# A change to a kernel

A Trainium2 kernel in Tile. Each change is traced through the code before it is run; then its result is given, and at the end why.

## The inputs

From the reference program:

~~~python
D_MODEL = 1024
BATCH = 1
SEQ = 1024
DEPTH = 1
DEC_BATCH = 8
DEC_SEQ = 4
PAST_LEN = 1024
PAGE_SIZE = 128
MIX_WIDTH = D_MODEL
ATTN_WIDTH = MIX_WIDTH // 2
CONV_WIDTH = MIX_WIDTH - ATTN_WIDTH
HEAD_DIM = 64
N_DIFF_HEADS = ATTN_WIDTH // (2 * HEAD_DIM)
CONV_KERNEL = 31
D_FF = ((8 * D_MODEL // 3 + 127) // 128) * 128
FFN_KERNEL = 3
Q_BLOCK = 128
LN_EPS = 1e-5
ALPHA = (2 * DEPTH) ** 0.25
BETA = (8 * DEPTH) ** -0.25
IN_COLS = 3 * ATTN_WIDTH + 2 * CONV_WIDTH
kernel_name = 'hymba_diffattn_conformer_convffn_deepnorm_step'
_first_inputs = setup_inputs
_narrow_inputs = setup_inputs
~~~

The reference program's inputs, by name, type and shape:

~~~text
x_prompt: float32 [1, 1024, 1024]
x_sample: float32 [8, 4, 1024]
c_prompt: float32 [1, 1024]
c_sample: float32 [8, 1024]
cache_k: float32 [1, 80, 128, 8, 64]
cache_v: float32 [1, 80, 128, 4, 128]
page_table: int32 [8, 8]
state_conv: float32 [1, 8, 30, 512]
state_ffn: float32 [1, 8, 2, 5632]
ln_emb_g: float32 [1024]
ln_emb_b: float32 [1024]
w_ada: float32 [1, 1024, 6144]
b_ada: float32 [1, 6144]
w_in: float32 [1, 1024, 2560]
lambda_q1: float32 [1, 64]
lambda_k1: float32 [1, 64]
lambda_q2: float32 [1, 64]
lambda_k2: float32 [1, 64]
subln_g: float32 [1, 128]
conv_w: float32 [1, 31, 512]
conv_b: float32 [1, 512]
conv_ln_g: float32 [1, 512]
conv_ln_b: float32 [1, 512]
w_out: float32 [1, 1024, 1024]
ln1_g: float32 [1, 1024]
ln1_b: float32 [1, 1024]
w_up: float32 [1, 1024, 5632]
ffn_conv_w: float32 [1, 3, 5632]
ffn_conv_b: float32 [1, 5632]
w_down: float32 [1, 2816, 1024]
ln2_g: float32 [1, 1024]
ln2_b: float32 [1, 1024]
~~~

## The kernel

This version passes the check below. Parts that the changes do not touch are left out, as marked.

~~~python
import math
from contextlib import ExitStack, nullcontext
import numpy as np
import concourse.bass as bass
import concourse.tile as tile
from concourse import mybir
from concourse.bass import ds
F32 = mybir.dt.float32
F32R = mybir.dt.float32r
I32 = mybir.dt.int32
AF = mybir.ActivationFunctionType
ALU = mybir.AluOpType
AX = mybir.AxisListType
D = 1024
KD = D // 128
SEQ = 1024
# ... lines 17 to 19 left out
T = SEQ + NS
NCH = 3
CH = T // NCH
PAST = 1024
NPG = PAST // 128
NPHYS = 80
H = 4
HD = 64
AW = 512
CW = 512
CK = 31
# ... lines 31 to 40 stand in the diff
ALPHA = 2.0 ** 0.25
EPS = 1e-5
LINIT = 0.8 - 0.6 * math.exp(-0.3 * 0)
SLOPES = [2.0 ** (-2 * (h + 1)) for h in range(H)]
MASKED = -1.0e30
TOK = (0, 128, CH - 128)
PRM = {}
_n = 0
for _name, _w in (("lne_g", 8), ("lne_b", 8), ("b_ada", 48), ("conv_w", 4 * CK), ("conv_b", 4), ("cln_g", 4),
# ... lines 50 to 54 left out
def prompt_cols(c):
    return CH if c < NCH - 1 else CH - NS
def body(tc, nc, io):
    ex = ExitStack()
    with ex:
        cpool = ex.enter_context(tc.tile_pool(name="const", bufs=1))
        wpool = ex.enter_context(tc.tile_pool(name="wring", bufs=3, side="right"))
        dpool = ex.enter_context(tc.tile_pool(name="dram", bufs=1, space=bass.MemoryType.DRAM))
        psA = ex.enter_context(tc.tile_pool(name="psA", bufs=2, space=bass.MemoryType.PSUM))
        psB = ex.enter_context(tc.tile_pool(name="psB", bufs=4, space=bass.MemoryType.PSUM))
        def tA():
            return psA.tile([128, 2, 512], F32, tag="A", name="psa")
        def tB():
            return psB.tile([128, 1, 512], F32, tag="B", name="psb")
        cst = cpool.tile([128, 288], F32, name="cst")
        nc.sync.dma_start(cst, io["cst"])
        ident = cst[:, 0:128]
        row_sl, row_nsl, row_a, row_b = (cst[:, 284 + i:285 + i] for i in range(4))
        csil = cpool.tile([128, KD, 32], F32, name="csil")
        nc.sync.dma_start(csil, io["cT"])
        prm = cpool.tile([128, NPRM], F32, name="prm")
        nc.sync.dma_start(prm, io["prm"])
# ... lines 77 to 83 left out
        eps = cpool.tile([128, 1], F32, name="eps")
        nc.vector.memset(eps, EPS)
        mod = cpool.tile([128, 48, 9], F32, name="mod")
        alph = cpool.tile([128, 32], F32, name="alph")
        G1 = cpool.tile([128, 8, 9], F32, name="G1")
        B1 = cpool.tile([128, 8, 9], F32, name="B1")
# ... lines 90 to 92 left out
        nc.sync.dma_start(pts, io["pt"])
# ... lines 94 to 96 left out
        kdram = dpool.tile([H, 2, 128, SEQ], F32, name="kdram")
        qdram = dpool.tile([H, 2, 128, SEQ], F32, name="qdram")
        xnd = dpool.tile([NCH, 128, KD, CH], F32, name="xnd")
        nc.vector.tensor_scalar(alph[:, 0:16], P("lne_g", 0, 16), ALPHA, None, op0=ALU.mult)
        nc.vector.tensor_scalar(alph[:, 16:32], P("ln1_g", 0, 16), ALPHA, None, op0=ALU.mult)
        wsrc = []
        for w, i in ORDER:
            wsrc += [io["w_in"][m] for m in ((16 + i, 12 + i) if w == "g" else (4 * "qkv".index(w) + i, ))]
        wsrc += [io["w_out"][m] for c in range(NCH) for m in range(KD)]
        for f0 in range(0, KF, FG):
# ... lines 107 to 113 stand in the diff
        ordered = [True]
        def prefetch_w(n):
            while len(wsrc) > hold[0] and len(wpos[1]) < n:
                st = wpool.tile([128, KD, 128], F32, tag="wst", name="wst", bufs=2)
                load(st, wsrc.pop(0))
                hi = wpool.tile([128, KD, 128], F32R, tag="whi", name="whi")
                lo = wpool.tile([128, KD, 128], F32R, tag="wlo", name="wlo")
                nc.scalar.copy(hi, st)
                nc.gpsimd.tensor_tensor(lo, st, hi.bitcast(F32), op=ALU.subtract)
                wpos[1].append((hi, lo))
        def next_w(ahead=WAHEAD):
            prefetch_w(1)
# ... lines 126 to 137 stand in the diff
            return ps
        def rstd(pool, var, shape):
            y = pool.tile(shape, F32, tag="rs_y", name="rs_y", bufs=1)
            nc.scalar.activation(y, var, AF.Abs_reciprocal_sqrt, bias=eps[:, 0:1])
            t = pool.tile(shape, F32, tag="rs_t", name="rs_t", bufs=1)
            nc.vector.scalar_tensor_tensor(t, var, EPS, y, op0=ALU.add, op1=ALU.mult)
            nc.vector.scalar_tensor_tensor(t, t, -0.5, y, op0=ALU.mult, op1=ALU.mult)
            nc.vector.scalar_tensor_tensor(y, t, 1.5, y, op0=ALU.add, op1=ALU.mult)
            return y
        def presum(pool, src, w, to, eng=None):
# ... lines 148 to 152 left out
            eng.tensor_tensor(s, src[:, 0:w, :], src[:, w:2 * w, :], op=ALU.add)
            while w > to:
                w //= 2
                eng.tensor_tensor(s[:, 0:w, :], s[:, 0:w, :], s[:, w:2 * w, :], op=ALU.add)
            return s
        def colsum(s, n, ones, bank=None):
            ps = (bank or tB)()
# ... lines 160 to 162 left out
        def norm_steps(pool, x, sq, nk, ones, to, tom=None):
# ... lines 164 to 167 left out
            def s2():
                mean = colsum(st["s"], tom, ones)
                nc.vector.tensor_tensor(x, x, mean[:, 0:1, :CH].to_broadcast([128, nk, CH]), op=ALU.subtract)
# ... lines 171 to 181 left out
        def newton(v, h, y):
            nc.vector.tensor_scalar(h.bitcast(I32), v.bitcast(I32), 1, None, op0=ALU.logical_shift_right)
            nc.vector.tensor_scalar(y.bitcast(I32), h.bitcast(I32), -1, 0x5f3759df, op0=ALU.mult, op1=ALU.add)
            for _ in range(3):
                nc.vector.scalar_tensor_tensor(h, y, -0.5, y, op0=ALU.mult, op1=ALU.mult)
                nc.vector.tensor_tensor(h, h, v, op=ALU.mult)
                nc.vector.scalar_tensor_tensor(y, h, 1.5, y, op0=ALU.add, op1=ALU.mult)
        def split(eng, hi, lo, x):
            nc.scalar.copy(hi, x)
            eng.tensor_tensor(lo, x, hi.bitcast(F32), op=ALU.subtract)
        def token_norm(pool, parts, outs):
            n = len(parts)
            mv = pool.tile([128, 2, 3], F32, tag="mv", name="mv")
            t = pool.tile([128, 4, 3], F32, tag="mt", name="mt")
            for j, x in enumerate(parts):
                bn = pool.tile([128, 2, 6], F32, tag="bn", name="bn")
# ... lines 198 to 206 stand in the diff
        def modulate(pool, c, xhat, G, B, hh, hl, ds_=range(KD), eng=None):
            npc = prompt_cols(c)
            for d in ds_:
                hf = pool.tile([128, CH], F32, tag="hf", name="hf", bufs=4)
                nc.vector.tensor_scalar(hf[:, :npc], xhat[:, d, :npc], G[:, d, 0:1], B[:, d, 0:1],
                                        op0=ALU.mult, op1=ALU.add)
                if npc < CH:
                    o = hf[:, npc:].rearrange("p (s q) -> p s q", q=QS)
                    i = xhat[:, d, npc:].rearrange("p (s q) -> p s q", q=QS)
                    nc.vector.tensor_tensor(o, i, G[:, d, 1:9].unsqueeze(2).to_broadcast([128, NSEQ, QS]), op=ALU.mult)
                    nc.vector.tensor_tensor(o, o, B[:, d, 1:9].unsqueeze(2).to_broadcast([128, NSEQ, QS]), op=ALU.add)
                nc.scalar.copy(hh[:, d, :], hf)
                (eng or nc.vector).tensor_tensor(hl[:, d, :], hf, hh[:, d, :].bitcast(F32), op=ALU.subtract)
        def affine(x, o):
            for d in range(KD):
                nc.gpsimd.tensor_scalar(x[:, d, :], x[:, d, :], alph[:, o + d:o + 1 + d], alph[:, o + 8 + d:o + 9 + d],
                                        op0=ALU.mult, op1=ALU.add)
        def load(dst, src):
            ins = nc.sync.dma_start(dst, src)
            if ordered[0]:
                tc.keep_in_program_order(ins)
        def ada_load(pool, b, bufs):
            wa = pool.tile([128, KD, 128], F32, tag="wada", name="wada", bufs=bufs)
            load(wa, io["w_ada"][b])
            return b, wa
        def ada_mm(pool, b, wa):
            ps = tA()
            for k in range(KD):
                g = k % 4
                nc.tensor.matmul(ps[32 * g:32 * g + 32, 0, :128], lhsT=csil[:, k, :], rhs=wa[:, k, :],
                                 start=(k < 4), stop=(k >= 4))
            sb = pool.tile([128, 128], F32, tag="adasb", name="adasb", bufs=3)
            nc.scalar.copy(sb, ps[:, 0, :128])
            return b, sb
        def ada_out(b, sb):
            pt = tB()
            nc.tensor.transpose(pt[:, 0, :128], sb, ident)
            m = mod[:, b, :]
            nc.vector.tensor_reduce(
                m, pt[:, 0, :128].rearrange("p (g r) -> p r g", g=4)[:, 0:9, :], axis=AX.X, op=ALU.add)
            nc.vector.tensor_scalar(m, m, P("b_ada", b), None, op0=ALU.add)
        def mod_coef(Gt, Bt, shift, g, b, d, n=1):
            sc = mod[:, shift + 8 + d:shift + 8 + d + n, :]
            for t, v in ((Gt, g), (Bt, b)):
                nc.vector.scalar_tensor_tensor(t[:, d:d + n, :], sc, 1.0,
                                               P(v, d, n).unsqueeze(2).to_broadcast([128, n, 9]),
                                               op0=ALU.add, op1=ALU.mult)
            nc.vector.tensor_tensor(Bt[:, d:d + n, :], Bt[:, d:d + n, :], mod[:, shift + d:shift + d + n, :], op=ALU.add)
# ... lines 255 to 263 left out
        hpool = pb.enter_context(tc.tile_pool(name="hp", bufs=1, side="right", reuse_waits="tile"))
        hh = [hpool.tile([128, KD, CH], F32R, name=f"hh{c}") for c in range(NCH)]
        hl = [hpool.tile([128, KD, CH], F32R, name=f"hl{c}") for c in range(NCH)]
        gpool = pb.enter_context(tc.tile_pool(name="gp", bufs=2, side="right", reuse_waits="tile"))
        fill = []
        def conv_tap(t, u, j):
            wj = P("conv_w", t * CK + j)
            acc, src = cv[:, t, :SEQ], u[:, j:j + SEQ]
            if j == 0:
                nc.vector.tensor_scalar(acc, src, wj, P("conv_b", t), op0=ALU.mult, op1=ALU.add)
            else:
                nc.vector.scalar_tensor_tensor(acc, src, wj, acc, op0=ALU.mult, op1=ALU.add)
        def conv_samples(t, us):
            w = P("conv_w", t * CK, CK).unsqueeze(1).to_broadcast([128, NSEQ, CK])
            pr = bpool.tile([128, QS, NSEQ, CK], F32, tag="qklo", name="pr", bufs=1)
            for q in range(QS):
                nc.gpsimd.tensor_tensor(pr[:, q], us[:, :, q:q + CK], w, op=ALU.mult)
# ... lines 281 to 302 stand in the diff
                if npc < CH:
                    nc.vector.tensor_tensor(us[:, :, CK - 1:], ps[:, 0, npc:CH].rearrange("p (s q) -> p s q", q=QS),
                                            sig[:, c, npc:].rearrange("p (s q) -> p s q", q=QS), op=ALU.mult)
                    nc.sync.dma_start(io["convT"][t][:, 0, :], u[:, SEQ:])
# ... lines 307 to 313 stand in the diff
            nc.scalar.activation(csil, csil, AF.Silu)
            xs = [pa.tile([128, KD, CH], F32, name=f"x{c}", bufs=1) for c in range(NCH)]
            raw = {}
            def load_x(c, i):
                n = 3 * c + i
                if 3 <= n < 7:
                    t = V[:, 2 * (n - 3):2 * (n - 3) + 2, :]
                else:
                    t = pa.tile([128, 2, 512], F32, tag="xr", name="xr", bufs=3)
                r0 = c * CH + TOK[i]
                load(t, io["x"][r0:r0 + 128, :].rearrange("t (i w) -> t i w", i=2))
                raw[c, i] = t
            def norm_x(c):
                t = [raw[c, i] for i in range(3)]
# ... lines 328 to 353 stand in the diff
                    load_ada()
                    cur = ada_mm(pa, *loaded.pop(0))
# ... lines 356 to 389 stand in the diff
        p1 = ExitStack()
        cvpool = p1.enter_context(tc.tile_pool(name="cvp", bufs=1, reuse_waits="tile"))
        cv = cvpool.tile([128, 4, T], F32, name="cv")
        tab = cvpool.tile([128, SEQ + 128], F32, tag="tab", name="tab")
        nc.sync.dma_start(tab, io["tab"])
        ntab = cvpool.tile([128, 60], F32, name="ntab")
        nc.sync.dma_start(ntab, io["ntab"])
# ... lines 397 to 400 left out
        bpool = b1.enter_context(tc.tile_pool(name="bp", bufs=2, reuse_waits="tile"))
        lq = cv[:, 0, :4 * HD].rearrange("p (i d) -> p i d", i=4)
        nc.sync.dma_start(lq, io["lamb"])
        for i in range(2):
            nc.vector.tensor_tensor(lq[:, 2 * i, :], lq[:, 2 * i, :], lq[:, 2 * i + 1, :], op=ALU.mult)
            nc.vector.tensor_reduce(lam[:, i:i + 1], lq[:, 2 * i, :], axis=AX.X, op=ALU.add)
        nc.scalar.activation(lam[:, 0:2], lam[:, 0:2], AF.Exp)
        nc.vector.tensor_tensor(lam[:, 2:3], lam[:, 1:2], lam[:, 0:1], op=ALU.subtract)
        nc.vector.tensor_scalar(lam[:, 2:3], lam[:, 2:3], -LINIT, None, op0=ALU.add)
        nlam, crow = lam[:, 2:3], lam[:, 3:4]
        nc.vector.scalar_tensor_tensor(crow, nlam, row_b, row_a, op0=ALU.mult, op1=ALU.add)
        ada, owed = [iter(range(16, 48)), None], [0.0]
        def unit(n):
            prev, ada[1] = ada[1], None
            b = next(ada[0], None)
            if prev:
                ada_out(*prev)
            if b is not None:
                ada[1] = ada_mm(bpool, *ada_load(bpool, b, 2))
            owed[0] = owed[0] + n if fill else 0.0
            while fill and owed[0] > 0:
                cost, f = fill.pop(0)
                owed[0] -= cost
                f()
        def proj(which, h, pool, st_args):
            w = {}
            def step(c):
                if c == 0:
                    w["w"] = next_w()
                    w["st"] = pool.tile([128, NCH, CH], F32, **st_args)
                st = w["st"].rearrange("p c t -> p (c t)")
                ps = gemm8(w["w"], hh[c], hl[c])
# ... lines 433 to 437 left out
                if c == NCH - 1:
                    fin(st)
            def fin(st):
                if which != "q":
                    nc.sync.dma_start(io[which + "T"][h], st)
                if which != "v":
                    hi = bpool.tile([128, SEQ], F32R, tag="qkhi", name="qkhi", bufs=1)
                    lo = bpool.tile([128, SEQ], F32R, tag="qklo", name="qklo", bufs=1)
                    nc.scalar.copy(hi, st[:, :SEQ])
                    nc.gpsimd.tensor_tensor(lo, st[:, :SEQ], hi.bitcast(F32), op=ALU.subtract)
# ... lines 448 to 450 left out
                if which == "k":
                    nc.vector.tensor_copy(kn[:, h, :], st[:, SEQ:])
                if which == "q":
                    for i in range(2):
                        nc.vector.tensor_copy(qb[64 * i:64 * i + 64, h, :, QS * i:QS * i + QS],
                                              st[64 * i:64 * i + 64, SEQ:].rearrange("p (s q) -> p s q", q=QS))
                if which == "v":
                    for kt4 in range(2):
                        ps = tB()
                        for j in range(4):
                            kt = kt4 * 4 + j
                            nc.tensor.transpose(ps[:, 0, j * 128:(j + 1) * 128], st[:, kt * 128:(kt + 1) * 128], ident)
                        nc.scalar.copy(V[:, kt4 * 4:kt4 * 4 + 4, h * 128:(h + 1) * 128],
                                       ps[:, 0, :].rearrange("p (j e) -> p j e", j=4))
                    ps = tB()
                    nc.tensor.transpose(ps[:NS, 0, :128], st[:, SEQ:], ident)
                    nc.scalar.copy(Vn[:, h * 128:(h + 1) * 128], ps[:NS, 0, :128])
# ... lines 468 to 475 stand in the diff
            def s1():
                total(x[:, 0:2, :], x[:, 2:4, :])
            def s2():
                mean = colsum(a, 1, ones_c, tA)
                nc.vector.tensor_tensor(x, x, mean[:, 0:1, :CH].to_broadcast([128, 4, CH]), op=ALU.subtract)
                nc.scalar.activation(a, x[:, 0:2, :], AF.Square)
# ... lines 482 to 484 left out
            def s4():
                var = colsum(a, 1, ones_c, tA)
                r = rstd(bpool, var[:, 0:1, :CH], [128, 1, CH])
                nc.vector.tensor_tensor(x, x, r.to_broadcast([128, 4, CH]), op=ALU.mult)
            def act():
                for t in range(4):
                    nc.scalar.activation(x[:, t, :], x[:, t, :], AF.Silu, bias=P("cln_b", t), scale=P("cln_g", t))
# ... lines 492 to 494 left out
        def load_k(h):
            ks = kqpools[h % 2].tile([128, 2, SEQ], F32R, tag="ks", name="ks", bufs=1)
# ... lines 497 to 508 left out
        for j, (w, i) in enumerate(ORDER[1:]):
            for f in glu(i) if w == "g" else proj(w, i, bpool, dict(tag="st", name="st")):
                f()
                unit(FILL)
            if w == "g" and all(o[0] != "g" for o in ORDER[j + 2:]):
                for c in range(NCH):
# ... lines 515 to 525 left out
        def rms(pool, o, ss, n, sq):
            t = pool.tile([128, 2, 8], F32, tag="rmst", name="rmst", bufs=1)
            v = ss
            nc.vector.scalar_tensor_tensor(v, ss, 1.0 / 128, sq, op0=ALU.mult, op1=ALU.add)
            newton(v, t[:, 0, :n], t[:, 1, :n])
            nc.gpsimd.tensor_tensor(o, o, t[:, 1, :n].unsqueeze(2).to_broadcast([128, n, 128]), op=ALU.mult)
        def samples_out(pool):
            def pick(s):
                return cst[:, 156 - QS * s:284 - QS * s]
            def s1():
                ps = tB()
# ... lines 537 to 540 left out
            def s2():
                ps = tB()
# ... lines 543 to 548 left out
            def s3():
                nc.vector.tensor_tensor_reduce(out=om[:, 1, :], in0=om[:, 0, :], in1=om[:, 0, :], scale=1.0,
                                               scalar=0.0, op0=ALU.mult, op1=ALU.add, accum_out=ss)
                rms(pool, om[:, 0:1, :], ss, 1, eps)
            def s4():
                ps = tB()
                nc.tensor.transpose(ps[:, 0, :128], om[:, 0, :], ident)
                nc.scalar.activation(oT[:, :, SEQ:], ps[:, 0, :128].rearrange("p (h t) -> p h t", h=H), AF.Copy,
                                     scale=subg)
# ... lines 558 to 562 left out
        with tc.tile_pool(name="pc", bufs=2, reuse_waits="tile") as pc:
            early, heads, scored = [], {}, {}
            class Sample:
# ... lines 566 to 584 left out
                def scores(self, part):
# ... lines 586 to 600 left out
                    bias = (tab[:, part * 512:(part + 1) * 512] if part < 2
# ... lines 602 to 620 left out
                        at = pc.tile([128, 512], F32, tag="at", name="at", bufs=AT)
# ... lines 622 to 631 left out
            class Half:
                def __init__(self, h, q0):
                    self.o = pc.tile([128, 4, 128], F32, tag="ho", name="ho", bufs=4)
                    self.ss = pc.tile([128, 4], F32, tag="hss", name="hss", bufs=4)
                    self.s0 = pc.tile([128, 4], F32, tag="hs0", name="hs0", bufs=4)
# ... lines 637 to 651 left out
            class Prompt:
# ... lines 653 to 662 left out
                def scores(self, m):
# ... lines 664 to 672 left out
                    p = pc.tile([128, 512 if w_ == 512 else SEQ + NS], F32, tag=f"p{w_}", name="p",
                                bufs=4 if w_ == 512 else 5)
                    nc.vector.tensor_tensor_reduce(
                        out=p[:, :n].rearrange("p (i w) -> p i w", i=nch), in0=ps[:, :nch, :w],
                        in1=tab[:, SEQ + 128 - n:].rearrange("p (i w) -> p i w", i=nch), scale=-SLOPES[self.h],
                        scalar=3.0e38, op0=ALU.add, op1=ALU.min, accum_out=self.mx[:, m:m + 1])
                    self.p.append(p)
                def exps(self):
                    for m, s in enumerate((self.s0, self.sm)):
                        p = self.p[m][:, :self.n]
                        nc.scalar.activation(p, p, AF.Exp, bias=self.mx[:, m:m + 1], scale=-1.0, accum_out=s)
                def combine(self):
                    sm, n = self.sm, self.n
                    nc.vector.reciprocal(sm, sm)
                    nc.vector.scalar_tensor_tensor(sm, self.s0, nlam, sm, op0=ALU.mult, op1=ALU.mult)
                    a = self.p[0][:, :n]
                    nc.vector.scalar_tensor_tensor(a, self.p[1][:, :n], sm, a, op0=ALU.mult, op1=ALU.add)
                def flip(self):
                    self.at = []
                    for k0 in range(0, self.qt + 1, 4):
                        k1 = min(k0 + 4, self.qt + 1)
                        ps = tB()
# ... lines 695 to 697 left out
                        at = pc.tile([128, 512], F32, tag="at", name="at", bufs=AT)
                        nc.scalar.copy(at[:, :(k1 - k0) * 128], ps[:, 0, :(k1 - k0) * 128])
                        self.at.append((at, k0, k1))
                def values(self):
                    po = tB()
# ... lines 703 to 717 left out
            late = [(3 + j, f) for j, f in enumerate(late)]
            hold[0] = 0
            late.append((NU - 3, lambda: prefetch_w(2)))
            smp = [Sample(s) for s in range(NSEQ)]
            extra = {}
            def plan(i, f):
                extra.setdefault(i, []).append(f)
# ... lines 725 to 737 left out
            for j, f in enumerate(samples_out(pc)):
# ... lines 739 to 743 left out
            for i in range(LOOK):
                start(i)
                pr[i].scores(1)
                if i < LOOK - 1:
                    pr[i].exps()
            pr[0].combine()
            for i, (h, qt) in enumerate(units):
                for f in loads.get(i, ()):
                    f()
                pr[i].flip()
# ... lines 754 to 766 stand in the diff
                if qt % 4 == 3:
                    heads[h, qt // 4].finish()
                    late.append((min(i + 5, NU - 1) if i < NU - 1 else NU, heads[h, qt // 4].turn))
                del pr[i]
            early.append(gemm8(next_w(), c0h, c0l))
            early.append(gemm8(next_w(), c0h, c0l))
# ... lines 773 to 777 left out
        rpool = ex.enter_context(tc.tile_pool(name="rp", bufs=1, side="right", reuse_waits="tile"))
        accs = [rpool.tile([128, KD, CH], F32, name=f"acc{c}") for c in range(NCH)]
        with tc.tile_pool(name="pe", bufs=2, reuse_waits="tile") as rt:
            hfs = cvpool.tile([128, 4, CH], F32, tag="qs", name="hfs", bufs=1)
            class Slots:
                n = 0
                def tile(self, shape, dt, tag, name, bufs=None):
                    if tag == "hf":
                        self.n += 1
                        return hfs[:, self.n % 4, :]
                    at = {"bs_s": "ks", "rs_y": "qb", "rs_t": "tab"}.get(tag)
                    return cvpool.tile(shape, dt, tag=at, name=name, bufs=1) if at else rt.tile(shape, dt, tag=tag, name=name)
            pe = Slots()
            cats = {0: (c0h, c0l)}
            def cat_steps(c):
                cs = slice(c * CH, (c + 1) * CH)
                def s3():
                    ch = rpool.tile([128, KD, CH], F32R, tag="cath", name="cath", bufs=3)
                    cl = rpool.tile([128, KD, CH], F32R, tag="catl", name="catl", bufs=3)
                    for i, src in ((1, cv), (0, oT)):
                        split(nc.gpsimd if i else nc.vector, ch[:, 4 * i:4 * i + 4, :], cl[:, 4 * i:4 * i + 4, :],
                              src[:, :, cs])
                    cats[c] = (ch, cl)
                return [s3]
            def project(c, hooks):
# ... lines 803 to 805 left out
                for m in range(KD):
                    ps = early.pop(0) if early else gemm8(next_w(), *cats[c])
                    residual(nc, pe, x[:, m, :], ps[:, 0, :], mod[:, 16 + m, :], npc)
                    for f in hooks.get(m, ()):
                        f()
            h2 = []
            def norm1_steps(c, pool):
                x = accs[c]
                if c < NCH - 1:
                    sq = opool.tile([128, KD, CH], F32, tag="c0h", name="sq")
                else:
                    sq = rpool.tile([128, KD, CH], F32, tag="cath", name="sq", bufs=3)
                def fin():
                    a = rpool.tile([128, KD, CH], F32R, tag="cath", name="h2h", bufs=3)
                    b = rpool.tile([128, KD, CH], F32R, tag="catl", name="h2l", bufs=3)
                    modulate(pool, c, x, G2, B2, a, b)
                    affine(x, 16)
                    h2.append((a, b))
                return norm_steps(pool, x, sq, KD, ones_d, 1) + [fin]
# ... lines 825 to 833 left out
        with tc.tile_pool(name="pf", bufs=2, reuse_waits="tile") as pf:
            stf = pf.tile([128, 44, NSEQ, 2], F32, name="stf", bufs=1)
            fst = pf.tile([128, 44, 9, 2], F32, name="fst", bufs=1)
            nc.sync.dma_start(stf, io["stf"])
            class Up:
                def __init__(self, f):
                    self.f, self.ms, self.up, self.us = f, (f, KF + f), [], []
                    for i, m in enumerate(self.ms):
                        up = pf.tile([128, 2 + SEQ], F32, tag=f"up{i}", name=f"up{i}")
                        us = pf.tile([128, NSEQ, 2 + QS], F32, tag=f"us{i}", name=f"us{i}")
# ... lines 844 to 847 left out
                    self.ah = pf.tile([128, NCH, CH], F32R, tag="ah", name="ah", bufs=2)
                    self.al = pf.tile([128, NCH, CH], F32R, tag="al", name="al", bufs=2)
                def chunk(self, c, ws):
                    npc, o = prompt_cols(c), c * CH
                    ts = []
                    for i, m in enumerate(self.ms):
                        ps = gemm8(ws[i] if ws else next_w(), *h2[c])
                        up, us = self.up[i], self.us[i]
                        t = pf.tile([128, CH], F32, tag=f"t{i}", name=f"t{i}")
                        nc.scalar.copy(up[:, 2 + o:2 + o + npc], ps[:, 0, :npc])
                        nc.scalar.activation(t, ps[:, 0, :CH], AF.Identity, bias=P("fb", m), scale=P("fw", m * 3 + 2))
                        if npc < CH:
                            nc.scalar.copy(us[:, :, 2:], ps[:, 0, npc:CH].rearrange("p (s q) -> p s q", q=QS))
                        for j in (1, 0):
                            w = P("fw", m * 3 + j)
                            nc.vector.scalar_tensor_tensor(t[:, :npc], up[:, o + j:o + j + npc], w, t[:, :npc],
                                                           op0=ALU.mult, op1=ALU.add)
                            if npc < CH:
                                tv = t[:, npc:].rearrange("p (s q) -> p s q", q=QS)
                                nc.vector.scalar_tensor_tensor(tv, us[:, :, j:j + QS], w, tv,
                                                               op0=ALU.mult, op1=ALU.add)
                        ts.append(t)
                    g = pf.tile([128, CH], F32, tag="g", name="g")
                    nc.scalar.activation(g, ts[0], AF.Silu)
                    nc.vector.tensor_tensor(g, g, ts[1], op=ALU.mult)
                    nc.scalar.copy(self.ah[:, c, :], g)
                    nc.gpsimd.tensor_tensor(self.al[:, c, :], g, self.ah[:, c, :].bitcast(F32), op=ALU.subtract)
                    if c == NCH - 1:
                        for i, m in enumerate(self.ms):
                            nc.gpsimd.tensor_scalar(fst[:, m, 0, :], self.up[i][:, SEQ:], 1.0, None, op0=ALU.mult)
                            nc.gpsimd.tensor_scalar(fst[:, m, 1:9, :], self.us[i][:, :, QS:], 1.0, None, op0=ALU.mult)
            def down(c, group, ws):
                npc = prompt_cols(c)
                for m in range(KD):
                    ps = tB()
                    mm3(ps[:, 0, :CH], [(w[0][:, m, :], w[1][:, m, :], u.ah[:, c, :], u.al[:, c, :])
                                        for u, w in zip(group, ws)])
                    residual(nc, pf, accs[c][:, m, :], ps[:, 0, :], mod[:, 40 + m, :], npc)
            def norm2(c):
                if c == 0:
                    gb = rpool.tile([128, 2, D], F32, tag="cath", name="gb", bufs=3)
# ... lines 889 to 910 stand in the diff
                            u.chunk(c, None)
# ... lines 912 to 922 stand in the diff
                        for c in range(NCH):
                            u.chunk(c, ws)
                ws = [next_w(0), next_w(1)]
                for c in range(NCH):
                    down(c, group, ws)
            nc.sync.dma_start(io["ffnT"], fst)
def residual(nc, pool, x, ps, gate, npc):
    nc.vector.scalar_tensor_tensor(x[:, :npc], ps[:, :npc], gate[:, 0:1], x[:, :npc], op0=ALU.mult, op1=ALU.add)
    if npc < CH:
        t = pool.tile([128, NSEQ, QS], F32, tag="rt", name="rt")
        nc.vector.tensor_tensor(t, ps[:, npc:CH].rearrange("p (s q) -> p s q", q=QS),
                                gate[:, 1:9].unsqueeze(2).to_broadcast([128, NSEQ, QS]), op=ALU.mult)
        xv = x[:, npc:].rearrange("p (s q) -> p s q", q=QS)
        nc.vector.tensor_tensor(xv, xv, t, op=ALU.add)
def constants():
# ... lines 938 to 947 left out
    dist = p + SEQ - np.arange(SEQ + 128)[None, :]
# ... lines 949 to 957 left out
def lay_out(i):
    i = {k: np.asarray(v) for k, v in i.items()}
    a = constants()
    a["x"] = np.concatenate([i["x_prompt"].reshape(SEQ, D), i["x_sample"].reshape(NS, D)])
    cT = np.concatenate([i["c_prompt"], i["c_sample"], np.zeros((23, D), i["c_prompt"].dtype)]).T
    a["cT"] = np.ascontiguousarray(cT.reshape(KD, 128, 32).transpose(1, 0, 2))
# ... lines 964 to 970 left out
    a["w_down"] = i["w_down"][0].reshape(KF, 128, KD, 128)
    parts = {
        "lne_g": cols(i["ln_emb_g"]), "lne_b": cols(i["ln_emb_b"]), "b_ada": cols(i["b_ada"][0]),
        "conv_w": i["conv_w"][0].reshape(CK, 4, 128).transpose(2, 1, 0).reshape(128, 4 * CK),
# ... lines 975 to 988 left out
    a["pt"] = i["page_table"].reshape(1, NSEQ * NPG)
    a["stc"] = np.ascontiguousarray(
        i["state_conv"][0].reshape(NSEQ, CK - 1, 4, 128).transpose(2, 3, 0, 1))
    a["stf"] = np.ascontiguousarray(i["state_ffn"][0].reshape(NSEQ, 2, 44, 128).transpose(3, 2, 0, 1))
    return a
OUTS = {"y": (T, D), "kT": (H, 128, T), "vT": (H, 128, T), "convT": (4, 128, 9, CK - 1), "ffnT": (128, 44, 9, 2)}
def collect(r):
    y = r["y"]
    kv = []
    for n, shape in (("kT", (2 * H, HD)), ("vT", (H, 2 * HD))):
        z = r[n].transpose(2, 0, 1)
        kv.append((z[:SEQ].reshape(1, 1, SEQ, *shape), z[SEQ:].reshape(1, NSEQ, QS, *shape)))
    conv = r["convT"].transpose(2, 3, 0, 1).reshape(9, CK - 1, CW)
# ... lines 1002 to 1005 left out
def kernel(**inputs):
# ... lines 1007 to 1011 left out
    io = {}
    for n, v in arrays.items():
        io[n] = nc.dram_tensor(n, v.shape, mybir.dt.from_np(v.dtype), kind="ExternalInput").ap()
    for n, s in OUTS.items():
        io[n] = nc.dram_tensor(n, s, F32, kind="ExternalOutput").ap()
# ... lines 1017 to 1020 left out
~~~

## The check

Each version is built for the chip and then run in the instruction-level simulator with its race detector on. The run must end, and the outputs must be finite and agree with the reference within bounds. A version can fail by a data race, a semaphore race, a deadlock, NaN or inf, wrong values, a read of memory that it has not written, or a refusal by the build. The simulator fills memory that was never written with NaN and refuses most reads of bytes that still belong to an earlier tile. Tile gives a tile its slot at its first write; tiles of one tag take their slots in the order in which the code first writes them, while other ready work may be reordered; a deadlock over slots is found when the kernel is built. The race detector takes semaphore waits and drains, with what follows from them, as order. Queue order serves between TensorE's matmuls and transposes, except in the row-tile case below; on another engine it does not order a compute instruction's write after an earlier compute instruction's read, whatever the distance. It also counts as data races, when nothing orders them, two engines on one PSUM bank and 32-partition quadrant, reads included; two matmuls from different row tiles of one tiling mode into one bank and quadrant; and two Pool instructions in which different Q7 cores both read or both write the same 16 partitions, the cores being counted from each operand's start partition. A wait on an engine's compute instruction covers its earlier compute instructions. Most reads of SBUF or PSUM bytes last written under another tensor's name are refused, padding included.

## Change 1, to the kernel above

~~~diff
--- before.py
+++ after.py
@@ -31,10 +31,12 @@
 FF = 2816
 KF = FF // 128
 FG = 2
-LOOK = 3
+LOOK = 2
 FILL = 3.25
 CN = 3
-AT = 4
+AT = 5
+EARLY = 2
+LAST = [("u", (0, 1)), ("d", (0, 1)), ("n", (0,)), ("u", (2,)), ("n", (1,)), ("d", (2,)), ("n", (2,))]
 ORDER = [("g", 0), ("g", 1), ("q", 0), ("q", 1), ("g", 2), ("q", 2), ("g", 3), ("q", 3), ("k", 0), ("k", 1), ("k", 2), ("k", 3), ("v", 0), ("v", 1), ("v", 2), ("v", 3)]
 WAHEAD = 2
 CHUNK_OUTER = (0, KF // FG - 1)
@@ -107,7 +109,8 @@
             ups = [io["w_up"][m] for f in range(f0, f0 + FG) for m in (f, KF + f)]
             downs = [io["w_down"][f] for f in range(f0, f0 + FG)]
             if f0 + FG == KF:
-                wsrc += (ups + downs) * NCH
+                for w, _ in LAST:
+                    wsrc += {"u": ups, "d": downs}.get(w, [])
             else:
                 wsrc += ups * (NCH if f0 // FG in CHUNK_OUTER else 1) + downs
         wpos, hold = [0, []], [len(wsrc) - 20]
@@ -126,12 +129,12 @@
             w = wpos[1].pop(0)
             prefetch_w(ahead)
             return w
-        def mm3(ps, pairs):
+        def mm3(ps, pairs, start=True, stop=True):
             n = len(pairs)
             for i, (wh, wl, xh, xl) in enumerate(pairs):
-                nc.tensor.matmul(ps, lhsT=wh, rhs=xh, start=(i == 0), stop=False)
+                nc.tensor.matmul(ps, lhsT=wh, rhs=xh, start=start and i == 0, stop=False)
                 nc.tensor.matmul(ps, lhsT=wh, rhs=xl, start=False, stop=False)
-                nc.tensor.matmul(ps, lhsT=wl, rhs=xh, start=False, stop=(i == n - 1))
+                nc.tensor.matmul(ps, lhsT=wl, rhs=xh, start=False, stop=stop and i == n - 1)
         def gemm8(w, hh, hl):
             ps = tB()
             mm3(ps[:, 0, :CH], [(w[0][:, k, :], w[1][:, k, :], hh[:, k, :], hl[:, k, :]) for k in range(KD)])
@@ -198,9 +201,12 @@
                 for i in range(2):
                     nc.vector.bn_stats(out=bn[:, i, :], in_=x[:, i, :])
                 nc.vector.bn_aggr(out=mv[:, :, j], in_=bn)
-            v, h, y, b = (t[:, i, :n] for i in range(4))
-            nc.vector.tensor_scalar(v, mv[:, 1, :n], EPS, None, op0=ALU.add)
-            newton(v, h, y)
+            h, y, b = (t[:, i, :n] for i in range(3))
+            v = mv[:, 1, :n]
+            nc.scalar.activation(y, v, AF.Abs_reciprocal_sqrt, bias=eps[:, 0:1])
+            nc.vector.scalar_tensor_tensor(h, v, EPS, y, op0=ALU.add, op1=ALU.mult)
+            nc.vector.scalar_tensor_tensor(h, h, -0.5, y, op0=ALU.mult, op1=ALU.mult)
+            nc.vector.scalar_tensor_tensor(y, h, 1.5, y, op0=ALU.add, op1=ALU.mult)
             nc.vector.scalar_tensor_tensor(b, mv[:, 0, :n], -1.0, y, op0=ALU.mult, op1=ALU.mult)
             for j, (x, o) in enumerate(zip(parts, outs)):
                 nc.scalar.activation(o, x, AF.Identity, bias=b[:, j:j + 1], scale=y[:, j:j + 1])
@@ -281,22 +287,22 @@
             acc = cv[:, t, SEQ:]
             nc.vector.tensor_reduce(acc.rearrange("p (s q) -> p q s", q=QS), pr, axis=AX.X, op=ALU.add)
             nc.vector.tensor_scalar(acc, acc, P("conv_b", t), None, op0=ALU.add)
-        def glu(t, first=False):
+        def glu(t, pre={}):
             sig = gpool.tile([128, NCH, CH], F32, tag="sig", name="sig", bufs=1)
             u = gpool.tile([128, CK - 1 + SEQ], F32, tag="u", name="u")
             us = gpool.tile([128, NSEQ, CK - 1 + QS], F32, tag="us", name="us")
             nc.gpsimd.memset(u[:, :CK - 1], 0.0)
             nc.sync.dma_start(us[:, :, :CK - 1], io["stc"][t])
-            w = {}
+            w = dict(pre)
             def gate(c):
-                if c == 0:
-                    w["g"] = next_w(1 if first else 2)
-                ps = gemm8(w["g"], hh[c], hl[c])
+                if c == 0 and not pre:
+                    w["g"] = next_w()
+                ps = w.pop(("g", c), None) or gemm8(w["g"], hh[c], hl[c])
                 nc.scalar.activation(sig[:, c, :], ps[:, 0, :CH], AF.Sigmoid)
             def value(c):
-                if c == 0:
+                if c == 0 and not pre:
                     w["a"] = next_w()
-                ps = gemm8(w["a"], hh[c], hl[c])
+                ps = w.pop(("a", c), None) or gemm8(w["a"], hh[c], hl[c])
                 npc = prompt_cols(c)
                 o = CK - 1 + c * CH
                 nc.vector.tensor_tensor(u[:, o:o + npc], ps[:, 0, :npc], sig[:, c, :npc], op=ALU.mult)
@@ -307,7 +313,7 @@
                     nc.sync.dma_start(io["convT"][t][:, 1:9, :], us[:, :, QS:])
                     fill.append((1, lambda: conv_samples(t, us)))
                     fill.extend((1, lambda j=j: conv_tap(t, u, j)) for j in range(CK))
-            order = [(f, c) for c in range(NCH) for f in (gate, value)] if first else \
+            order = [(f, c) for c in range(NCH) for f in (gate, value)] if pre else \
                 [(f, c) for f in (gate, value) for c in range(NCH)]
             return [lambda f=f, c=c: f(c) for f, c in order]
         with tc.tile_pool(name="pa", bufs=2, reuse_waits="tile") as pa:
@@ -328,26 +334,40 @@
                 token_norm(pa, t, t)
             def flip_x(c):
                 for d in range(KD):
-                    ps = tB()
+                    ps = tA()
                     for i in range(3):
                         nc.tensor.transpose(ps[:, 0, TOK[i]:TOK[i] + 128],
                                             raw[c, i][:, d // 4, (d % 4) * 128:(d % 4) * 128 + 128], ident)
                     nc.scalar.copy(xs[c][:, d, :], ps[:, 0, :CH])
-            for i in range(3):
-                load_x(0, i)
             blocks, loaded = [w + d for d in range(KD) for w in (0, 8)], []
             def load_ada():
                 while blocks and len(loaded) < 4:
+                    if len(blocks) == 14:
+                        prefetch_w(2)
                     if len(blocks) == 6:
                         for i in range(3):
-                            load_x(1, i)
-                    if len(blocks) == 4:
-                        prefetch_w(2)
+                            load_x(NCH - 1, i)
                     loaded.append(ada_load(pa, blocks.pop(0), 4))
-                if not blocks and ordered[0]:
-                    for i in range(3):
-                        load_x(2, i)
+                if not blocks:
                     ordered[0] = False
+            pre = {}
+            def mod_early(d):
+                if not pre:
+                    for n in "ga":
+                        pre[n] = next_w(0)
+                        for c in range(EARLY):
+                            pre[n, c] = tB()
+                for c in range(EARLY):
+                    modulate(pa, c, xs[c], G1, B1, hh[c], hl[c], (d, ))
+                    for n in "ga":
+                        mm3(pre[n, c][:, 0, :CH], [(pre[n][0][:, d, :], pre[n][1][:, d, :],
+                                                    hh[c][:, d, :], hl[c][:, d, :])], d == 0, d == KD - 1)
+            for c in range(EARLY):
+                for i in range(3):
+                    load_x(c, i)
+            for c in range(EARLY):
+                norm_x(c)
+                flip_x(c)
             prev = None
             for d in range(KD):
                 for _ in range(2):
@@ -356,34 +376,19 @@
                     if prev:
                         ada_out(*prev)
                     prev = cur
-                if d == 1:
-                    norm_x(0)
-                if d == 2:
-                    flip_x(0)
-                if d == 5:
-                    norm_x(1)
-                if d == 7:
-                    flip_x(1)
                 if d:
                     mod_coef(G1, B1, 0, "lne_g", "lne_b", d - 1)
-                if d == 3:
-                    modulate(pa, 0, xs[0], G1, B1, hh[0], hl[0], range(3))
-                if d > 3:
-                    modulate(pa, 0, xs[0], G1, B1, hh[0], hl[0], (d - 1, ))
+                    mod_early(d - 1)
+                if d == 6:
+                    norm_x(NCH - 1)
             ada_out(*prev)
             mod_coef(G1, B1, 0, "lne_g", "lne_b", KD - 1)
-            modulate(pa, 0, xs[0], G1, B1, hh[0], hl[0], (KD - 1, ))
-            first = glu(0, True)
-            first[0]()
-            first[1]()
-            modulate(pa, 1, xs[1], G1, B1, hh[1], hl[1])
-            norm_x(2)
-            first[2]()
-            first[3]()
-            flip_x(2)
-            modulate(pa, 2, xs[2], G1, B1, hh[2], hl[2])
-            first[4]()
-            first[5]()
+            mod_early(KD - 1)
+            first = glu(0, pre)
+            flip_x(NCH - 1)
+            modulate(pa, NCH - 1, xs[NCH - 1], G1, B1, hh[NCH - 1], hl[NCH - 1])
+            for f in first:
+                f()
             for c in range(NCH):
                 affine(xs[c], 0)
                 nc.sync.dma_start(xnd[c], xs[c])
@@ -468,8 +473,13 @@
             return [lambda c=c: step(c) for c in range(NCH)]
         def conv_norm(c):
             x = cv[:, :, c * CH:(c + 1) * CH]
-            a, b = (bpool.tile([128, SEQ], F32, tag=t, name=f"cn{i}", bufs=1)[:, :2 * CH].rearrange("p (t w) -> p t w", t=2)
-                    for i, t in enumerate(("qkhi", "qklo")))
+            def scratch(i):
+                if c % 2:
+                    t = bpool.tile([128, SEQ], F32, tag=("qkhi", "qklo")[i], name=f"cn{i}", bufs=1)
+                else:
+                    t = gpool.tile([128, CK - 1 + SEQ], F32, tag="u", name=f"cn{i}")
+                return t[:, :2 * CH].rearrange("p (t w) -> p t w", t=2)
+            a, b = scratch(0), scratch(1)
             def total(u, v):
                 nc.gpsimd.tensor_tensor(a, u, v, op=ALU.add)
                 nc.gpsimd.tensor_tensor(a[:, 0, :], a[:, 0, :], a[:, 1, :], op=ALU.add)
@@ -754,13 +764,13 @@
                 start(i + LOOK)
                 if i + LOOK - 1 < NU:
                     pr[i + LOOK - 1].exps()
+                for f in extra.get(i, ()):
+                    f()
                 pr[i].values()
                 if i + LOOK < NU:
                     pr[i + LOOK].scores(1)
                 if i + 1 < NU:
                     pr[i + 1].combine()
-                for f in extra.get(i, ()):
-                    f()
                 for j, f in late:
                     if j == i:
                         f()
@@ -889,22 +899,65 @@
                     nc.sync.dma_start(gb, io["ln2"])
                     norm2.gb = gb
                 gb = norm2.gb
+                last = c == NCH - 1
                 for i in range(3):
-                    ps = tA()
+                    if last and i != 1:
+                        ps = [tB()[:, 0, :] for _ in range(2)]
+                    else:
+                        two = tA()
+                        ps = [two[:, 0, :], two[:, 1, :]]
                     for d in range(KD):
-                        nc.tensor.transpose(ps[:, d // 4, (d % 4) * 128:(d % 4) * 128 + 128],
+                        nc.tensor.transpose(ps[d // 4][:, (d % 4) * 128:(d % 4) * 128 + 128],
                                             accs[c][:, d, TOK[i]:TOK[i] + 128], ident)
-                    y = pf.tile([128, 2, 512], F32, tag="y", name="y")
-                    token_norm(pf, [ps], [y])
-                    yf = y.rearrange("p i w -> p (i w)")
-                    nc.vector.tensor_tensor(yf, yf, gb[:, 0, :], op=ALU.mult)
-                    (nc.gpsimd if c < NCH - 1 else nc.vector).tensor_tensor(yf, yf, gb[:, 1, :], op=ALU.add)
+                    mv = pf.tile([128, 2], F32, tag="nmv", name="nmv", bufs=3)
+                    t = pf.tile([128, 3], F32, tag="nmt", name="nmt", bufs=3)
+                    bn = pf.tile([128, 2, 6], F32, tag="bn", name="bn")
+                    for j in range(2):
+                        nc.vector.bn_stats(out=bn[:, j, :], in_=ps[j])
+                    nc.vector.bn_aggr(out=mv, in_=bn)
+                    v, h, r = (t[:, j:j + 1] for j in range(3))
+                    if c:
+                        nc.scalar.activation(r, mv[:, 1:2], AF.Abs_reciprocal_sqrt, bias=eps[:, 0:1])
+                        nc.vector.scalar_tensor_tensor(h, mv[:, 1:2], EPS, r, op0=ALU.add, op1=ALU.mult)
+                        nc.vector.scalar_tensor_tensor(h, h, -0.5, r, op0=ALU.mult, op1=ALU.mult)
+                        nc.vector.scalar_tensor_tensor(r, h, 1.5, r, op0=ALU.add, op1=ALU.mult)
+                    else:
+                        nc.vector.tensor_scalar(v, mv[:, 1:2], EPS, None, op0=ALU.add)
+                        newton(v, h, r)
+                    y = pf.tile([128, 2, 512], F32, tag="y", name="y", bufs=3)
                     r0 = c * CH + TOK[i]
                     s0 = 32 if i == 2 else 0
-                    nc.sync.dma_start(io["y"][r0 + s0:r0 + 128, :], yf[s0:, :])
+                    for j in range(2):
+                        nc.vector.scalar_tensor_tensor(y[:, j, :], ps[j], mv[:, 0:1], gb[:, 0, j * 512:j * 512 + 512],
+                                                       op0=ALU.subtract, op1=ALU.mult)
+                    for j in range(2):
+                        b = gb[:, 1, j * 512:j * 512 + 512]
+                        if last and i != 1:
+                            nc.vector.scalar_tensor_tensor(y[:, j, :], y[:, j, :], r, b, op0=ALU.mult, op1=ALU.add)
+                        else:
+                            nc.scalar.activation(y[:, j, :], y[:, j, :], AF.Copy, scale=r)
+                            nc.gpsimd.tensor_tensor(y[:, j, :], y[:, j, :], b, op=ALU.add)
+                        if last:
+                            nc.sync.dma_start(io["y"][r0 + s0:r0 + 128, j * 512:j * 512 + 512], y[s0:, j, :])
+                    if not last:
+                        nc.sync.dma_start(io["y"][r0 + s0:r0 + 128, :], y[s0:].rearrange("p i w -> p (i w)"))
             hooks = norm1_steps(2, pf)
             for gi in range(KF // FG):
                 group = [Up(f) for f in range(gi * FG, gi * FG + FG)]
+                if gi == KF // FG - 1:
+                    for w, cs in LAST:
+                        if w == "n":
+                            norm2(*cs)
+                        if w == "d":
+                            ws = [next_w(0), next_w(1)]
+                            for c in cs:
+                                down(c, group, ws)
+                        if w == "u":
+                            for u in group:
+                                ws = [next_w(0), next_w(1)] if len(cs) > 1 else None
+                                for c in cs:
+                                    u.chunk(c, ws)
+                    continue
                 if gi in CHUNK_OUTER:
                     for c in range(NCH):
                         for u in group:
@@ -912,11 +965,6 @@
                             for f in hooks[:2]:
                                 f()
                             del hooks[:2]
-                        if gi == KF // FG - 1:
-                            down(c, group, [next_w(0), next_w(1)])
-                            norm2(c)
-                    if gi == KF // FG - 1:
-                        continue
                 else:
                     for u in group:
                         ws = [next_w(0), next_w(1)]
~~~

### Trace

1. The hunks in order.
   - Constants: LOOK 3→2, AT 4→5, new EARLY=2 and the LAST schedule.
   - wsrc: the last group's weight order follows LAST.
   - mm3: new start/stop arguments.
   - token_norm: Newton on integer bits becomes Abs_reciprocal_sqrt plus one step; tile `mt` keeps its shape.
   - glu: takes `pre`, PSUM tiles and weights made earlier.
   - flip_x: PSUM tag B becomes A. load_ada and the x loads are reordered.
   - mod_early: new, four tag-B PSUM tiles accumulated over d. The d loop and its tail are rewritten around it.
   - conv_norm: scratch from gpool tag `u` for even c.
   - Attention loop: `extra` runs before `values`.
   - norm2: own statistics, tags `nmv`, `nmt`, `y` with 3 slots, tag-B tiles for the last chunk.
   - The last FFN group walks LAST.

2. Weight order. LAST gives wsrc ups, downs, ups, downs, since "n" adds nothing. Consumption: ("u",(0,1)) takes `ws = [next_w(0), next_w(1)]` for each of two u, which is 4 ups in the order (f, KF+f). ("d",(0,1)) takes 2 downs. ("u",(2,)) has `ws = None`, so `u.chunk(c, None)` calls next_w() for m = f and KF+f for each u, 4 ups. ("d",(2,)) takes 2. The sequences agree, and each norm2(c) follows its down(c). Closed.

3. mm3. With the defaults, `start=start and i == 0` equals the old `i == 0`. In mod_early each call has one pair. At d=0 the first matmul starts; at d=1..6 none starts or stops; at d=7 the third stops. Does another start in the same bank clear the bits? Each `tB()` tile is [128,1,512] F32, 2 KiB, one whole bank, and two live tiles do not share a bank. The accumulation is sound as long as the four tiles keep their slots throughout.

4. PSUM supply. psA has bufs=2 of [128,2,512] F32, two banks each, 4 banks. psB has bufs=4 of one bank, 4 banks. That is all 8 banks of the Trainium skill's PSUM page. Neither pool line is in the diff, so tag B has exactly four slots.

5. Who holds tag B in the new first phase? mod_early on its first call runs
   `for n in "ga": pre[n] = next_w(0); for c in range(EARLY): pre[n, c] = tB()`.
   EARLY is 2, so the tiles are (g,0), (g,1), (a,0), (a,1): four. Slots are taken at first write, which is mm3 in this same call: for c=0, g then a; for c=1, g then a. After mod_early(0) all four slots of tag B are claimed, as earlier ada_out tiles release them.

6. When do those four release? A release follows every accessor. The matmuls into each tile continue to `mod_early(KD - 1)`, d=7. After that the readers are in glu: `ps = w.pop(("g", c), None) or gemm8(...)` then the Sigmoid activation, and in value the tensor_tensor against sig. Glu is called after `mod_early(KD - 1)`. No tile of the four can release before its d=7 matmuls are done.

7. Does anything between d=0 and d=7 need tag B? The loop by hand:
   - d=0: blocks 0 and 8 go through ada_mm; ada_out(block 0) runs in the second inner trip. No mod_early.
   - d=1: ada_mm(block 1), ada_out(block 8), ada_mm(block 9), ada_out(block 1). Then mod_coef for d=0 and mod_early(0). These ada_out tiles come before the four and release normally.
   - d=2: ada_mm(block 2), then `ada_out(*prev)` for block 9. The unchanged ada_out begins `pt = tB()` and writes it with `nc.tensor.transpose(pt[:, 0, :128], sb, ident)`. This is a fifth tag-B tile while four are open.
   ada_mm uses `ps = tA()` and flip_x now uses `ps = tA()`, so those two stay clear of tag B; ada_out does not.

8. Can the fifth tile wait and still be served? Its write needs one of the four to release. Each needs the matmul of mod_early(7), and before that of mod_early(1). mod_early(1) reads hh[c][:, 1, :], which modulate writes from G1[:, 1] and B1[:, 1]. mod_coef makes those from mod blocks 1 and 9: `sc = mod[:, shift + 8 + d ...]` is block 9 at d=1. Block 9 is written by the tensor_reduce in ada_out(block 9), from exactly the `pt` that waits.
   The cycle is: pt(block 9) ← slot of a pre tile ← mod_early(1..7) on that tile ← G1[:,1] ← mod[:,9] ← pt(block 9).

9. Could reordering break the cycle? First writes of one tag go in code order, so pt(block 9) cannot take a slot before the four pre tiles. Even if the pre tiles were later, all blocks up to 15 are needed before the last early product, and the code order fixes them behind. Neither DMA nor engine choice alters it, as the dependency is through data. No left-out line lies between these statements: the diff prints the entire d loop apart from the context `if prev: ada_out(*prev)`, `prev = cur`, and both ada_out and tB are printed.

10. The weight ring in this phase. prefetch_w(2) at 14 blocks left loads two pairs, `pre["g"]` and `pre["a"]` take them with `next_w(0)`, and whi/wlo have 3 slots each. No trouble there.

11. x buffers. c=0 takes three `xr` slots, n=3..6 use V slices, n=7 and 8 take `xr` again after flip_x(0) has read the first ones, and flip_x(0) precedes those loads. V is written by proj("v") only later. Closed.

12. token_norm: v is `mv[:, 1, :n]`, written by bn_aggr; y is written by the activation, h by the next instruction, both before they are read. eps is set at the start. norm2 writes mv, r, h likewise before reads; each scalar_tensor_tensor there has one PSUM tensor, ps[j], and gb from SBUF. The PSUM page allows one PSUM tensor input for VectorE. The gpsimd add takes y and gb, both SBUF. Closed.

13. norm2's last chunk, i=0 and 2: two tB tiles each, read by bn_stats and the y operation and then released. No held set there, so four slots suffice.

14. conv_norm with even c takes two `u` tiles from a two-slot tag. They are needed after the conv_taps have read the older u tiles; when exactly the steps are put into the queue stands in left-out lines. The verdict does not need it.

15. Weighing. The space growth, `at` by 2 KiB and `y` by 4 KiB, lies in pools whose totals cannot be formed from the printed lines. The slot cycle is certain on every schedule and is met as the scheduler gives out slots, before any simulation. Forecast: the build finds a deadlock over tag B, four accumulating PSUM tiles against the `tB()` in ada_out at d=2.

Verdict before the run: it deadlocks (chance of passing: 3 in 100).

### Result

The version deadlocked.

~~~text
DeadlockException: Deadlock detected!
Tile u_1586 (needed by I-1588, InstMemset from kernel.py::294) is waiting for a slot of tag 'u' (without tag= or offset=, a tile's tag is its name) of pool 'gp' (bufs=2); all of that tag's slots are held by u_758, u_961.
Tile us_1587 (needed by I-1589, InstDMACopy from kernel.py::295) is waiting for a slot of tag 'us' (without tag= or offset=, a tile's tag is its name) of pool 'gp' (bufs=2); all of that tag's slots are held by us_759, us_962.
Tile whi_973 (needed by I-975, InstTensorCopy from kernel.py::124) is waiting for a slot of tag 'whi' (without tag= or offset=, a tile's tag is its name) of pool 'wring' (bufs=3); all of that tag's slots are held by whi_264, whi_270, whi_967.
Tile wst_1124 (needed by I-1125, InstDMACopy from kernel.py::231) is waiting for a slot of tag 'wst' (without tag= or offset=, a tile's tag is its name) of pool 'wring' (bufs=2); all of that tag's slots are held by wst_971, wst_977.
Tile psb_380 (needed by I-381, InstMatmult from kernel.py::249) is waiting for a slot of tag 'B' of pool 'psB' (bufs=4); all of that tag's slots are held by psb_343, psb_344, psb_345, psb_346.
Tile adasb_435 (needed by I-436, InstTensorCopy from kernel.py::245) is waiting for a slot of tag 'adasb' (without tag= or offset=, a tile's tag is its name) of pool 'pa' (bufs=3); all of that tag's slots are held by adasb_334, adasb_378, adasb_395.
Tile wada_503 (needed by I-504, InstDMACopy from kernel.py::231) is waiting for a slot of tag 'wada' (without tag= or offset=, a tile's tag is its name) of pool 'pa' (bufs=4); all of that tag's slots are held by wada_384, wada_424, wada_446, wada_486.
Tile psa_488 (needed by I-489, InstMatmult from kernel.py::242) is waiting for a slot of tag 'A' of pool 'psA' (bufs=2); all of that tag's slots are held by psa_426, psa_448.
If the tiles on a line above must be live at the same time, raise bufs= for their tag or give some of them another tag.
[cut]
~~~

## Trying a fix

Steps 7 and 8 found this fault. The message's psb_380 is the `pt` of `ada_out` at d=2, waiting for tag 'B' (bufs=4), and the holders psb_343 to psb_346 are the four `pre` tiles. The message is cut at its end.

~~~diff
--- before.py
+++ after.py
@@ -246,5 +246,5 @@
             return b, sb
         def ada_out(b, sb):
-            pt = tB()
+            pt = tA()
             nc.tensor.transpose(pt[:, 0, :128], sb, ident)
             m = mod[:, b, :]
~~~

Tag A is free of long-held tiles in this phase: `ada_mm` and `flip_x` release theirs after one copy, and `pt` after one reduce, so two slots serve in code order. PSUM stays at 8 banks. The four `pre` tiles keep tag B alone until `glu`. Risks: later `unit` calls also move to tag A, users of it may stand in left-out lines, and the larger `at` and `y` may exceed space that could not be totalled. Chance of passing: 77 in 100.

The patched version passed the check.

The pass confirms that the slot cycle is gone and that no second fault that the check reports lay behind it; the patched version was not run on a chip. The patch cures the fault and keeps every part of the change. It gives up tag B for the later `ada_out` calls from `unit` as well, where those tiles now share two slots with `ada_mm`. With `psA` left as it is, more slots for `psB` were no way out, as all 8 banks are taken.

## Why change 1 failed

The rule is that a slot is given at first write, in code order within a tag, and comes back only after the tile's last use. The four slots come from `psB` with `bufs=4`. Before the change, the tag-B tiles of `flip_x` and `ada_out` were each released after one read, and the products of glu began only when the ada loop had ended.

On a chip. The build stops while the instructions are being ordered, so no program exists and nothing reaches a chip.

The trace in hindsight. The forecast of a deadlock was right; steps 5 to 8 decided it.

Step 9 is false in "the diff prints the entire d loop apart from the context `if prev: ada_out(*prev)`": the diff prints those lines, and omits `load_ada()` and `cur = ada_mm(pa, *loaded.pop(0))`, which the kernel prints.

Step 12 is false in "each scalar_tensor_tensor there has one PSUM tensor, ps[j]": in norm2 only the `op0=ALU.subtract` call reads `ps[j]`; the refinement calls on `h` and `r` and the last-chunk call on `y` read none. Neither touches the finding.

The space doubt of step 15 and the queue order of step 14 rested on left-out lines; the patched version passed with those lines as they are.

To carry over. When a change keeps tiles open across a loop, as the PSUM accumulators are here, count the tag's slots against every tile that the loop's other helpers take from the same tag, and check whether what the open tiles still wait for comes through those tiles.
